# A change to a kernel

A Trainium2 kernel in Tile for eight cores. Each change is traced through the code before it is run; then its result is given, and at the end why.

## The inputs

From the reference program:

~~~python
D_MODEL = 2048
BATCH = 1
SEQ = 256
DEPTH = 1
D_MIX = D_MODEL
ATTN_HEADS = 8
HEAD_DIM = 128
D_ATTN = ATTN_HEADS * HEAD_DIM
SGU_GROUPS = 8
SGU_GROUP_DIM = (D_MIX - D_ATTN) // SGU_GROUPS
D_SGU = SGU_GROUPS * SGU_GROUP_DIM
D_IN = 3 * D_ATTN + 2 * D_SGU
MOBA_BLOCK = 256
MOBA_TOPK = 3
Q_CHUNK = 32
SGU_CHUNK = 128
D_FF = 5632
EPS = 1e-6
NEG_INF = -1e30
kernel_name = 'hymba_moba_sgu_macaron'
_drawn_inputs = setup_float32
def setup_float32(seed: int = 0) -> dict:
    key = jax.random.key(0)
    ks = jax.random.split(key, 20)
    n = lambda k, shape, s: jax.random.normal(k, shape, jnp.float32) * s
    gain = lambda k, shape: 1.0 + 0.05 * jax.random.normal(k, shape, jnp.float32)
    L = DEPTH
    return {
        'x': n(ks[0], (BATCH, SEQ, D_MODEL), 1.0),
        'ffn1_norm': gain(ks[1], (L, D_MODEL)),
        'ffn1_w_gate': n(ks[2], (L, D_MODEL, D_FF), D_MODEL ** -0.5),
        'ffn1_w_up': n(ks[3], (L, D_MODEL, D_FF), D_MODEL ** -0.5),
        'ffn1_w_down': n(ks[4], (L, D_FF, D_MODEL), D_FF ** -0.5),
        'mix_norm': gain(ks[5], (L, D_MODEL)),
        'w_in': n(ks[6], (L, D_MODEL, D_IN), D_MODEL ** -0.5),
        'q_norm': gain(ks[7], (L, HEAD_DIM)),
        'k_norm': gain(ks[8], (L, HEAD_DIM)),
        'sgu_ln_gain': gain(ks[9], (L, D_SGU)),
        'sgu_ln_bias': n(ks[10], (L, D_SGU), 0.02),
        'sgu_w_spatial': n(ks[11], (L, SGU_GROUPS, SGU_CHUNK, SGU_CHUNK), 0.5 * SGU_CHUNK ** -0.5),
        'sgu_b_spatial': 1.0 + 0.1 * jax.random.normal(ks[12], (L, SGU_GROUPS, SGU_CHUNK), jnp.float32),
        'attn_out_gain': gain(ks[13], (L, D_ATTN)),
        'sgu_out_gain': gain(ks[14], (L, D_SGU)),
        'w_out': n(ks[15], (L, D_MIX, D_MODEL), D_MIX ** -0.5),
        'ffn2_norm': gain(ks[16], (L, D_MODEL)),
        'ffn2_w_gate': n(ks[17], (L, D_MODEL, D_FF), D_MODEL ** -0.5),
        'ffn2_w_up': n(ks[18], (L, D_MODEL, D_FF), D_MODEL ** -0.5),
        'ffn2_w_down': n(ks[19], (L, D_FF, D_MODEL), D_FF ** -0.5),
    }
def setup_float32(seed=0):
    import zlib
    import numpy as np
    out = dict(_drawn_inputs(seed))
    spreads = {}
    factors = {'sgu_ln_gain': 7.062, 'sgu_ln_bias': 34.419, 'ffn2_norm': 3.972}
    for name, (base, spread) in spreads.items():
        noise = np.random.default_rng([zlib.crc32(name.encode()), seed]).standard_normal(out[name].shape)
        drawn = base * np.exp(spread * noise) if base else spread * noise
        out[name] = __import__('jax').numpy.asarray(drawn.astype(out[name].dtype))
    for name, factor in factors.items():
        out[name] = (out[name] * factor).astype(out[name].dtype)
    return out
def setup_inputs():
    return {k: jnp.asarray(v).astype(jnp.bfloat16) for k, v in setup_float32(0).items()}
~~~

## The kernel

This version passes the check below.

~~~python
import contextlib
from concourse import bass, mybir
F32 = mybir.dt.float32
BF16 = mybir.dt.bfloat16
ACT = mybir.ActivationFunctionType
ALU = mybir.AluOpType
AX = mybir.AxisListType
SH = ("core_a", "core_b", "hbm")
EPS = 1e-6
NEG = -1e30
D = 2048
FS = 704
CH = ((0, 256), (256, 512), (512, 704))
DEPTH = 5
def input_shard_spec():
    col = (None, None, SH)
    row = (None, SH, None)
    return {
        "ffn1_w_gate": col, "ffn1_w_up": col, "ffn1_w_down": row,
        "ffn2_w_gate": col, "ffn2_w_up": col, "ffn2_w_down": row,
        "sgu_ln_gain": (None, SH), "sgu_ln_bias": (None, SH),
        "sgu_w_spatial": (None, SH, None, None), "sgu_b_spatial": (None, SH, None),
        "attn_out_gain": (None, SH), "sgu_out_gain": (None, SH),
    }
def kernel(tc, ins, outs):
    nc = tc.nc
    out = outs[0]
    groups = [list(range(8))]
    v, s, g, t = nc.vector, nc.scalar, nc.gpsimd, nc.tensor
    with contextlib.ExitStack() as st:
        pool = st.enter_context(tc.sbuf_pool(name="const", bufs=1))
        wp = st.enter_context(tc.sbuf_pool(name="weights", bufs=1))
        work = st.enter_context(tc.sbuf_pool(name="work", bufs=2))
        sm = st.enter_context(tc.sbuf_pool(name="small", bufs=2))
        pb = st.enter_context(tc.psum_pool(name="pb", bufs=1))
        def bank(tag, shape=(128, 512)):
            return pb.tile(list(shape), F32, name=f"bk{tag}", tag=tag)
        ntb = [0]
        def tbank(tag=None):
            ntb[0] += 1
            return pb.tile([128, 4, 128], BF16, name="tb", tag=tag or ("T" if ntb[0] % 2 else "X"))
        E = mybir.EngineType
        st.enter_context(tc.manual_schedule(engines={E.PE, E.SP, E.Activation, E.DVE, E.Pool}))
        ident = pool.tile([128, 128], BF16, name="ident")
        v.memset(ident[:], 1.0)
        g.affine_select(out=ident[:], in_=ident[:], pattern=[[-1, 128]], compare_op=ALU.is_equal, fill=0.0, base=0, channel_multiplier=1)
        one = pool.tile([128, 512], BF16, name="one")
        v.memset(one[:], 1.0)
        mhalf = pool.tile([128, 2], F32, name="mhalf")
        v.memset(mhalf[:], -0.5)
        xs = [[pool.tile([128, 512], BF16, name=f"xs{h}{c}") for c in range(4)] for h in range(2)]
        xv = ins["x"][0].rearrange("(h p) (c f) -> p h c f", p=128, f=512)
        vec1 = pool.tile([16, 128], BF16, name="vec1")
        s.dma_start(out=vec1[:], in_=ins["ffn1_norm"][0].rearrange("(k p) -> k p", p=128))
        s.dma_start(out=xs[1][0][:], in_=xv[:, 1, 0])
        loads, hold = [], []
        def data_dep(d, on):
            tc.add_manual_dep(d.ins, on.ins.name,
                              mybir.DependencyInfo(mybir.DependencyClass.Sync, mybir.DependencyReason.DATA),
                              reason="load order")
        def ld(out_, in_, depth=DEPTH):
            d = nc.sync.dma_start(out=out_, in_=in_)
            while hold:
                data_dep(d, hold.pop())
            if len(loads) >= depth:
                data_dep(d, loads[-depth])
            loads.append(d)
        gu = [wp.tile([128, 2, FS], BF16, name=f"gu{k}") for k in range(16)]
        dn = [wp.tile([128, D], BF16, name=f"dn{k}") for k in range(6)]
        def load_gu(n, k):
            for j, u in enumerate(("gate", "up")):
                yield ld(gu[k][:, j], ins[f"{n}_w_{u}"][0, k * 128:(k + 1) * 128, :], 4 if n == "ffn2" and k < 3 else DEPTH)
        def load_dn(n, k, c):
            r = 128 if k < 5 else 64
            ld(dn[k][0:r, c * 1024:(c + 1) * 1024], ins[f"{n}_w_down"][0, k * 128:k * 128 + r, c * 1024:(c + 1) * 1024], 4)
        def load_ffn2():
            for k in range(16):
                yield from load_gu("ffn2", k)
            for c in range(2):
                for k in range(6):
                    yield load_dn("ffn2", k, c)
        ld(xs[0][0][:], xv[:, 0, 0])
        for k in range(16):
            list(load_gu("ffn1", k))
            if k in (1, 4, 8):
                for h in range(2):
                    ld(xs[h][(k + 2) // 3][:], xv[:, h, (k + 2) // 3])
        for k in range(6):
            for c in range(2):
                load_dn("ffn1", k, c)
        pid = nc.sync.partition_id()
        w1 = [wp.tile([128, 3, 4, 128], BF16, name=f"w1{k}") for k in range(4)]
        w2 = [wp.tile([128, 2, 4, 128], BF16, name=f"w2{k}") for k in range(4)]
        wiv = ins["w_in"][0].rearrange("(k p) (j c) -> p j k c", p=128, j=5)
        for k in range(4):
            for i, j in ((0, 0), (1, 1), (2, 4)):
                ld(w1[k][:, i], wiv[:, j, 4 * k:4 * k + 4, bass.ds(pid * 128, 128)], 4)
        for k in range(4):
            for i, j in ((0, 2), (1, 3)):
                ld(w2[k][:, i], wiv[:, j, 4 * k:4 * k + 4, bass.ds(pid * 128, 128)], 4)
        wo = [wp.tile([128, 4, 256], BF16, name=f"wo{i}") for i in range(4)]
        wov = ins["w_out"][0].rearrange("(k p) (j c) -> p j k c", p=128, j=2)
        for i in range(4):
            for j in range(2):
                ld(wo[i][:, :, j * 128:(j + 1) * 128], wov[:, j, 4 * i:4 * i + 4, bass.ds(pid * 128, 128)], 4)
        aT = [[pool.tile([128, 2, 128], BF16, name=f"aT{h}{i}") for i in range(3)] for h in range(2)]
        for h in range(2):
            v.memset(aT[h][2][64:128, 1], 0.0)
        v.memset(dn[5][64:128, :], 0.0)
        mask = pool.tile([128, 256], BF16, name="mask")
        v.memset(mask[:], 0.0)
        g.affine_select(out=mask[:], in_=mask[:], pattern=[[-1, 256]], compare_op=ALU.is_ge, fill=NEG, base=128, channel_multiplier=1)
        dm = pool.tile([128, 1], F32, name="dm")
        def table(func, after):
            s.activation(out=dm[:], in_=after, func=func)
        table(ACT.Silu, mhalf[:, 0:1])
        pw = bank("X")
        for _ in range(8):
            t.matmul(pw[:], lhsT=one[:, 0:128], rhs=one[:], start=True, stop=True)
        c1 = pool.tile([128, 16], F32, name="c1")
        p = tbank()
        t.transpose(out=p[:, 0, 0:16], in_=vec1[:], identity=ident[0:16, 0:16])
        v.tensor_copy(out=c1[:], in_=p[:, 0, 0:16])
        xT = [[pool.tile([128, 4, 128], BF16, name=f"xT{h}{c}", tag=f"xT{h}{c}") for c in range(4)] for h in range(2)]
        def x_t(h, c):
            p = tbank()
            for i in range(4):
                t.transpose(out=p[:, i], in_=xs[h][c][:, i * 128:(i + 1) * 128], identity=ident[:])
            v.tensor_tensor(out=xT[h][c][:], in0=p[:], in1=c1[:, 4 * c:4 * c + 4].unsqueeze(2).broadcast_to([128, 4, 128]), op=ALU.mult)
        def rsq(out_, in_, eps=EPS):
            v.tensor_scalar(out=out_, in0=in_, scalar1=eps, scalar2=None, op0=ALU.add)
            g.tensor_tensor(out=out_, in0=out_, in1=mhalf[:, 0:out_.shape[1]], op=ALU.pow)
        rs = {}
        xms = [pool.tile([128, 4], F32, name=f"xms{h}") for h in range(2)]
        def x_sq(h, c):
            junk = work.tile([128, 512], BF16, name="junk")
            s.activation(out=junk[:], in_=xs[h][c][:], func=ACT.Square, scale=D ** -0.5, accum_out=xms[h][:, c:c + 1])
        def x_stat(h):
            ms = sm.tile([128, 1], F32, name="ms")
            v.tensor_reduce(out=ms[:], in_=xms[h][:], axis=AX.X, op=ALU.add)
            rs[h] = sm.tile([128, 1], F32, name="rs0")
            rsq(rs[h][:], ms[:])
        def xt(name, shape):
            return [pool.tile(shape, BF16, name=f"{name}{h}") for h in range(2)]
        rs1, ag1, agm, ag2 = xt("rs1", [128, 8, 256]), xt("ag1", [128, 8, 258]), xt("agm", [128, 8, 260]), xt("ag2", [128, 8, 258])
        rs2, agf = ([pool.tile([128, 8, 128], BF16, name=f"{nm}{i}") for i in range(4)] for nm in ("rs2", "agf"))
        bufs = [b for l in (rs1, ag1, agm, ag2, rs2, agf) for b in l]
        cc = st.enter_context(tc.collective(replica_groups=groups, shared_outs=[b[:] for b in bufs], sems=16))
        nsem = [0]
        def xch(dst, src, **kw):
            sem = cc.sems[nsem[0]]
            nsem[0] += 1
            inc = cc.remote_dma_broadcast_einops(dst, src, remote_sem=sem, **kw)
            cc.wait_inc(sem, inc, acquire=[dst])
        def a2a(dst, src):
            xch(dst[:], src[:], rearrange="R p S f -> S p R f")
        def ag(dst, src):
            xch(dst[:], src[:], repeat="R p f -> S p R f")
        def take(it, n):
            last = None
            for _ in range(n):
                e = next(it, it)
                if e is it:
                    break
                last = e
            return last
        def gu_steps(h, lhs, banks):
            for k in range(16):
                for (c0, c1_), b in zip(CH, banks):
                    n = c1_ - c0
                    t.matmul(b[:, 0:2 * n], lhsT=lhs(k), rhs=gu[k][:, :, c0:c1_], start=(k == 0), stop=(k == 15))
                    yield
        def act_pre(h, banks, r):
            a = work.tile([128, FS], BF16, name="a")
            act = work.tile([128, FS], BF16, name="act")
            for (c0, c1_), b in zip(CH, banks):
                n = c1_ - c0
                s.activation(out=a[:, c0:c1_], in_=b[:, 0:n], func=ACT.Silu, scale=r[:])
                v.scalar_tensor_tensor(out=act[:, c0:c1_], in0=b[:, n:2 * n], scalar=r[:], in1=a[:, c0:c1_], op0=ALU.mult, op1=ALU.mult)
            return a, act
        def act_tr(h, act, tag=None):
            for i, (c0, c1_) in enumerate(CH):
                p = tbank(tag)
                t.transpose(out=p[:, 0], in_=act[:, c0:c0 + 128], identity=ident[:])
                m = c1_ - c0 - 128
                t.transpose(out=p[0:m, 1], in_=act[:, c0 + 128:c1_], identity=ident[:])
                if i == 0:
                    s.copy(out=aT[h][0][:], in_=p[:, 0:2])
                elif i == 1:
                    v.tensor_copy(out=aT[h][1][:], in_=p[:, 0:2])
                else:
                    s.copy(out=aT[h][2][:, 0], in_=p[:, 0])
                    s.copy(out=aT[h][2][0:64, 1], in_=p[0:64, 1])
                yield
        def ys_out(ys, n, b):
            o = ys[:, 4 * (n % 2):4 * (n % 2) + 4, (n // 2) * 128:(n // 2) * 128 + 128]
            i = b[:].rearrange("p (r f) -> p r f", r=4)
            if n % 2:
                return s.copy(out=o, in_=i)
            return v.tensor_copy(out=o, in_=i)
        def put_stat(dst, stat):
            v.tensor_copy(out=dst[:, 0:1], in_=stat)
            return v.tensor_tensor(out=dst[:, 1:2], in0=stat, in1=dst[:, 0:1], op=ALU.subtract)
        def gathered_rs(buf, n):
            ms = sm.tile([128, 1], F32, name="gms")
            v.tensor_reduce(out=ms[:], in_=buf[:, :, 256:258], axis=AX.XY, op=ALU.add)
            r = sm.tile([128, 1], F32, name=n)
            rsq(r[:], ms[:])
            return r, ms
        x1 = {}
        def x1_sum(h, tags):
            sq = [work.tile([128, 128], BF16, name=f"sq{j}") for j in range(2)]
            snd = work.tile([128, 258], BF16, name="snd1")
            for j in range(2):
                b = bank(tags[j], (128, 128))
                for r in range(8):
                    t.matmul(b[:], lhsT=rs1[h][:, r, j * 128:(j + 1) * 128], rhs=ident[:], start=(r == 0), stop=False)
                t.matmul(b[:], lhsT=xo2[:, h, j * 128:(j + 1) * 128], rhs=ident[:], start=False, stop=True)
                s.activation(out=sq[j][:], in_=b[:], func=ACT.Square, scale=0.5 * D ** -0.5)
                v.tensor_scalar(out=snd[:, j * 128:(j + 1) * 128], in0=b[:], scalar1=gm[:, j:j + 1], scalar2=None, op0=ALU.mult)
                yield sq, snd
        def x1_send(h, tag, sq, snd):
            b = bank(tag, (128, 1))
            for j in range(2):
                t.matmul(b[:], lhsT=sq[j][:], rhs=one[:, 0:1], start=(j == 0), stop=(j == 1))
            d = put_stat(snd[:, 256:258], b[:])
            ag(ag1[h], snd)
            return d
        def x1_keep(h, tag):
            b = bank(tag, (128, 256))
            for r in range(8):
                t.matmul(b[:], lhsT=ident[:], rhs=rs1[h][:, r], start=(r == 0), stop=False)
                yield
            t.matmul(b[:], lhsT=ident[:], rhs=xo2[:, h], start=False, stop=True)
            x1[h] = pool.tile([128, 256], F32, name=f"x1{h}", tag=f"xT{h}0")
            s.activation(out=x1[h][:], in_=b[:], func=ACT.Copy, scale=0.5)
            yield
        kT = [pool.tile([128, 128], BF16, name=f"kT{h}") for h in range(2)]
        vv = [pool.tile([128, 2, 128], BF16, name=f"vv{h}") for h in range(2)]
        def w_in(h, w, parts):
            ps = [bank(tag, (128, n, 128)) for _, n, tag in parts]
            for k in range(16):
                l = ag1[h][:, k % 8, (k // 8) * 128:(k // 8) * 128 + 128]
                for p, (j, n, _) in zip(ps, parts):
                    t.matmul(p[:], lhsT=l, rhs=w[k // 4][:, j:j + n, k % 4], start=(k == 0), stop=(k == 15))
                yield ps
        CG = 0.044715
        KG = (2 / 3.141592653589793) ** 0.5
        class Mix:
            def __init__(self, h, bs, bg, bo):
                self.h, self.n = h, h + 1
                self.bs, self.bo, self.bg = bs, bo, bg
                self.snd = work.tile([128, 260], BF16, name="msnd")
                self.nst = sm.tile([128, 2], F32, name="mst")
                self.jk = work.tile([128, 128], BF16, name="jk")
            def stat(self):
                h = self.h
                self.r, ms = gathered_rs(ag1[h], "rsm")
                self.em = sm.tile([128, 2], F32, name="em")
                for i, e in enumerate((EPS, 4 * EPS)):
                    v.tensor_scalar(out=self.em[:, i:i + 1], in0=ms[:], scalar1=EPS, scalar2=e, op0=ALU.add, op1=ALU.mult)
                self.rg = sm.tile([128, 1], F32, name="rg")
                v.tensor_scalar(out=self.rg[:], in0=self.r[:], scalar1=CG * KG, scalar2=None, op0=ALU.mult)
            def mask(self):
                n = self.n
                self.ps = bank(self.bs, (128, 256))
                t.matmul(self.ps[:, 0:128 * n], lhsT=ident[:], rhs=mask[:, 256 - 128 * n:256], start=True, stop=False)
            def qk(self, p, pg):
                self.pg = pg
                fs = []
                for j, nm in ((1, "fk"), (0, "fqr")):
                    ms2 = sm.tile([128, 1], F32, name="m" + nm)
                    s.activation(out=self.jk[:], in_=p[:, j], func=ACT.Square, scale=128 ** -0.5, accum_out=ms2[:])
                    f = sm.tile([128, 1], F32, name=nm)
                    v.tensor_scalar(out=f[:], in0=ms2[:], scalar1=self.em[:, 0:1], scalar2=None, op0=ALU.add)
                    g.tensor_tensor(out=f[:], in0=f[:], in1=mhalf[:, 0:1], op=ALU.pow)
                    fs.append(f)
                self.q = work.tile([128, 128], BF16, name="q")
                self.k = work.tile([128, 128], BF16, name="k")
                s.copy(out=self.q[:], in_=p[:, 0])
                v.tensor_scalar(out=self.k[:], in0=p[:, 1], scalar1=fs[0][:], scalar2=None, op0=ALU.mult)
                self.fr = fs[1]
            def fqs(self):
                self.fq = sm.tile([128, 2], F32, name="fq")
                for i, e in enumerate((128 ** -0.5, -(128 ** -0.5))):
                    v.tensor_scalar(out=self.fq[:, i:i + 1], in0=self.fr[:], scalar1=e, scalar2=None, op0=ALU.mult)
            def tq(self):
                self.pq = tbank("T")
                t.transpose(out=self.pq[:, 0], in_=self.q[:], identity=ident[:])
                self.qT = work.tile([128, 128], BF16, name="qT")
                v.tensor_scalar(out=self.qT[:], in0=self.pq[:, 0], scalar1=gqk[:], scalar2=None, op0=ALU.mult)
            def tk(self):
                pk = tbank("X")
                t.transpose(out=pk[:, 0], in_=self.k[:], identity=ident[:])
                s.copy(out=kT[self.h][:], in_=pk[:, 0])
            def score(self):
                n, ps = self.n, self.ps
                for j in range(n):
                    t.matmul(ps[:, j * 128:(j + 1) * 128], lhsT=self.qT[:], rhs=kT[j][:], start=False, stop=(j == n - 1))
            def smax(self):
                n, ps = self.n, self.ps
                mx = sm.tile([128, 1], F32, name="mx")
                v.tensor_reduce(out=mx[:], in_=ps[:, 0:128 * n], axis=AX.X, op=ALU.max)
                self.nm = sm.tile([128, 1], F32, name="nm")
                v.tensor_tensor(out=self.nm[:], in0=mx[:], in1=self.fq[:, 1:2], op=ALU.mult)
            def sexp(self):
                n, ps = self.n, self.ps
                self.pe = work.tile([128, 256], BF16, name="pe")
                self.sx = sm.tile([128, 1], F32, name="sumx")
                s.activation(out=self.pe[:, 0:128 * n], in_=ps[:, 0:128 * n], func=ACT.Exp, scale=self.fq[:, 0:1], bias=self.nm[:], accum_out=self.sx[:])
            def norm(self):
                n, sx = self.n, self.sx
                ri = sm.tile([128, 1], F32, name="ri")
                v.reciprocal(out=ri[:], in_=sx[:])
                v.tensor_scalar(out=self.pe[:, 0:128 * n], in0=self.pe[:, 0:128 * n], scalar1=ri[:], scalar2=None, op0=ALU.mult)
            def tp(self):
                n = self.n
                pp = tbank("T")
                for j in range(n):
                    t.transpose(out=pp[:, j], in_=self.pe[:, j * 128:(j + 1) * 128], identity=ident[:])
                self.pT = work.tile([128, 2, 128], BF16, name="pT")
                v.tensor_copy(out=self.pT[:, 0:n], in_=pp[:, 0:n])
            def gelu(self, p, nm, lin=None):
                z = work.tile([128, 128], F32, name=nm)
                s.activation(out=z[:], in_=p, func=ACT.Square, scale=self.r[:])
                yield z
                v.scalar_tensor_tensor(out=z[:], in0=z[:], scalar=1 / CG, in1=p, op0=ALU.add, op1=ALU.mult)
                yield z
                s.activation(out=z[:], in_=z[:], func=ACT.Tanh, scale=self.rg[:])
                yield z
                v.scalar_tensor_tensor(out=z[:], in0=z[:], scalar=1.0, in1=p if lin is None else lin, op0=ALU.add, op1=ALU.mult)
                yield z
            def gate1(self, n):
                if n:
                    if not hasattr(self, "zg"):
                        self.zg = self.gelu(self.pg[:, 0], "zg")
                    self.z = take(self.zg, n)
            def u1(self, n):
                if not hasattr(self, "zu"):
                    self.zu = self.gelu(self.p2[:, 1], "zu", vv[self.h][:, 1])
                self.uz = take(self.zu, n)
            def gate2(self):
                z = self.z
                bs = sm.tile([128, 6], F32, name="bs")
                v.bn_stats(out=bs[:], in_=z[:])
                self.mv = sm.tile([128, 2], F32, name="mv")
                v.bn_aggr(out=self.mv[:], in_=bs[:])
                self.rl = sm.tile([128, 1], F32, name="rl")
                v.tensor_tensor(out=self.rl[:], in0=self.mv[:, 1:2], in1=self.em[:, 1:2], op=ALU.add)
                g.tensor_tensor(out=self.rl[:], in0=self.rl[:], in1=mhalf[:, 0:1], op=ALU.pow)
            def gate3(self):
                t1 = work.tile([128, 128], F32, name="t1")
                v.scalar_tensor_tensor(out=t1[:], in0=self.z[:], scalar=self.mv[:, 0:1], in1=lng[:, 0], op0=ALU.subtract, op1=ALU.mult)
                self.t1 = t1
            def gate4(self):
                self.gn = work.tile([128, 128], BF16, name="gn")
                v.tensor_scalar(out=self.gn[:], in0=self.t1[:], scalar1=self.rl[:], scalar2=None, op0=ALU.mult)
            def spatial(self):
                pm = bank(self.bg, (128, 128))
                t.matmul(pm[:], lhsT=wsT[:], rhs=lng[:, 1], start=True, stop=False)
                t.matmul(pm[:], lhsT=wsT[:], rhs=self.gn[:], start=False, stop=True)
                self.pm = pm
            def val(self):
                s.activation(out=vv[self.h][:], in_=self.p2[:], func=ACT.Copy, scale=self.r[:])
            def u(self):
                self.sg = work.tile([128, 128], BF16, name="sg")
                v.scalar_tensor_tensor(out=self.sg[:], in0=self.pm[:], scalar=hb[:], in1=self.uz[:], op0=ALU.add, op1=ALU.mult)
            def pv(self):
                n = self.n
                pt, pf = bank(self.bo[0], (128, 128)), bank(self.bo[1], (128, 128))
                for j in range(n):
                    t.matmul(pt[:], lhsT=self.pT[:, j], rhs=vv[j][:, 0], start=(j == 0), stop=(j == n - 1))
                for j in range(n):
                    t.matmul(pf[:], lhsT=vv[j][:, 0], rhs=self.pT[:, j], start=(j == 0), stop=(j == n - 1))
                s.activation(out=self.jk[:], in_=pt[:], func=ACT.Square, scale=1 / 32.0, accum_out=self.nst[:, 0:1])
                v.tensor_scalar(out=self.snd[:, 0:128], in0=pf[:], scalar1=c2[:, 6:7], scalar2=None, op0=ALU.mult)
            def fin(self):
                pg = tbank("X")
                t.transpose(out=pg[:, 0], in_=self.sg[:], identity=ident[:])
                s.activation(out=self.jk[:], in_=self.sg[:], func=ACT.Square, scale=1 / 32.0, accum_out=self.nst[:, 1:2])
                snd = self.snd
                v.tensor_scalar(out=snd[:, 128:256], in0=pg[:, 0], scalar1=c2[:, 7:8], scalar2=None, op0=ALU.mult)
                v.tensor_copy(out=snd[:, 256:258], in_=self.nst[:])
                d = v.tensor_tensor(out=snd[:, 258:260], in0=self.nst[:], in1=snd[:, 256:258], op=ALU.subtract)
                ag(agm[self.h], snd)
                return d
        x2 = {}
        def w_out(h, tag):
            ms = sm.tile([128, 2], F32, name="wms")
            v.tensor_reduce(out=ms[:], in_=agm[h][:, :, 256:260].rearrange("p r (l a) -> p a r l", a=2), axis=AX.XY, op=ALU.add)
            r2 = sm.tile([128, 2], F32, name="wr")
            rsq(r2[:], ms[:])
            pa, ps = bank(tag[0], (128, 256)), bank(tag[1], (128, 256))
            for a, p in enumerate((pa, ps)):
                for r in range(8):
                    k = a * 8 + r
                    t.matmul(p[:], lhsT=agm[h][:, r, a * 128:(a + 1) * 128], rhs=wo[k // 4][:, k % 4], start=(r == 0), stop=(r == 7))
                    if k == 7:
                        tmp = work.tile([128, 256], F32, name="wtmp")
                        v.scalar_tensor_tensor(out=tmp[:], in0=pa[:], scalar=r2[:, 0:1], in1=x1[h][:], op0=ALU.mult, op1=ALU.add)
                    yield
            x2b = work.tile([128, 256], BF16, name="x2b")
            v.scalar_tensor_tensor(out=x2b[:], in0=ps[:], scalar=r2[:, 1:2], in1=tmp[:], op0=ALU.mult, op1=ALU.add)
            nst = sm.tile([128, 1], F32, name="nst")
            j2 = work.tile([128, 256], BF16, name="j2", tag="junk")
            s.activation(out=j2[:], in_=x2b[:], func=ACT.Square, scale=D ** -0.5, accum_out=nst[:])
            yield x2b, nst, tmp, ps, r2
        def x2_keep(h, x2b, nst, tmp, ps, r2):
            x2[h] = pool.tile([128, 256], F32, name=f"x2{h}", tag=f"xT{h}1")
            v.scalar_tensor_tensor(out=x2[h][:], in0=ps[:], scalar=r2[:, 1:2], in1=tmp[:], op0=ALU.mult, op1=ALU.add)
        def x2_send(h, x2b, nst, tmp, ps, r2):
            snd = work.tile([128, 258], BF16, name="snd")
            pn = tbank("T")
            for j in range(2):
                t.transpose(out=pn[:, j], in_=x2b[:, j * 128:(j + 1) * 128], identity=ident[:])
            v.tensor_tensor(out=snd[:, 0:256].rearrange("p (j f) -> p j f", j=2), in0=pn[:, 0:2],
                            in1=c2[:, 2:4].unsqueeze(2).broadcast_to([128, 2, 128]), op=ALU.mult)
            d = put_stat(snd[:, 256:258], nst[:])
            ag(ag2[h], snd)
            return d
        def down_g(h, rhs):
            b = bank(rhs[1])
            for k in range(6):
                t.matmul(b[:], lhsT=aT[h][k // 2][:, k % 2], rhs=rhs[0](dn[k]), start=(k == 0), stop=(k == 5))
                yield b
        def down_n(h, rhs):
            return take(down_g(h, rhs), 6)
        def warm(n, tag="X"):
            b = bank(tag)
            for _ in range(n):
                t.matmul(b[:], lhsT=one[:, 0:128], rhs=one[:], start=True, stop=True)
        bA = [bank(f"A{i}") for i in range(3)]
        bB = [bank(f"B{i}") for i in range(3)]
        sA = gu_steps(0, lambda k: xT[0][k // 4][:, k % 4], bA)
        sB = gu_steps(1, lambda k: xT[1][k // 4][:, k % 4], bB)
        x_t(0, 0)
        x_t(1, 0)
        for k in range(16):
            if k in (3, 7, 11):
                for h in range(2):
                    x_t(h, k // 4 + 1)
            take(sA, 3)
            if k in (1, 5, 9, 13):
                x_sq(0, k // 4)
                x_sq(1, k // 4)
            if k == 13:
                x_stat(0)
                x_stat(1)
            take(sB, 1 + k % 2)
        vec2 = pool.tile([9, 128], BF16, name="vec2")
        gpid = g.partition_id()
        for i, nm in enumerate(("mix_norm", "ffn2_norm")):
            g.dma_start(out=vec2[2 * i:2 * i + 2], in_=ins[nm][0].rearrange("(j c) -> j c", j=2)[:, bass.ds(gpid * 128, 128)])
        for i, nm in enumerate(("q_norm", "k_norm", "attn_out_gain", "sgu_out_gain")):
            g.dma_start(out=vec2[4 + i:5 + i], in_=ins[nm][0:1, :])
        g.dma_start(out=vec2[8:9], in_=ins["sgu_b_spatial"][0, 0:1, :])
        lng = pool.tile([128, 2, 128], BF16, name="lng")
        g.dma_start(out=lng[:, 0], in_=ins["sgu_ln_gain"][0:1, :].broadcast_to([128, 128]))
        g.dma_start(out=lng[:, 1], in_=ins["sgu_ln_bias"][0:1, :].broadcast_to([128, 128]))
        wsp = pool.tile([128, 128], BF16, name="wsp")
        g.dma_start(out=wsp[:], in_=ins["sgu_w_spatial"][0, 0])
        xo = pool.tile([128, 2, 256], BF16, name="xo")
        for j in range(2):
            g.dma_start(out=xo[:, :, j * 128:(j + 1) * 128],
                        in_=ins["x"][0].rearrange("(h p) (j c) -> p h j c", p=128, j=2)[:, :, j, bass.ds(gpid * 128, 128)])
        a, act = act_pre(0, bA, rs[0])
        take(sB, 4)
        for _ in act_tr(0, act):
            take(sB, 1)
        ysA = work.tile([128, 8, 256], BF16, name="ys", tag="ys")
        ysB = work.tile([128, 8, 256], BF16, name="ys", tag="ys")
        dA = [bank(tg) for tg in ("A0", "A1", "A2", "X")]
        for k in range(6):
            for n in range(4):
                t.matmul(dA[n][:], lhsT=aT[0][k // 2][:, k % 2], rhs=dn[k][:, n * 512:(n + 1) * 512], start=(k == 0), stop=(k == 5))
            if k == 4:
                c2 = pool.tile([128, 9], F32, name="c2")
                p = tbank("T")
                t.transpose(out=p[:, 0, 0:9], in_=vec2[:], identity=ident[0:9, 0:9])
                v.tensor_copy(out=c2[:], in_=p[:, 0, 0:9])
                g.affine_select(out=wsp[:], in_=wsp[:], pattern=[[-1, 128]], compare_op=ALU.is_ge, fill=0.0, base=0, channel_multiplier=1)
                wsT = pool.tile([128, 128], BF16, name="wsT")
                t.transpose(out=p[:, 1], in_=wsp[:], identity=ident[:])
                v.tensor_scalar(out=wsT[:], in0=p[:, 1], scalar1=0.5, scalar2=None, op0=ALU.mult)
                gqk = pool.tile([128, 1], F32, name="gqk")
                v.tensor_tensor(out=gqk[:], in0=c2[:, 4:5], in1=c2[:, 5:6], op=ALU.mult)
                hb = pool.tile([128, 1], F32, name="hb")
                v.tensor_scalar(out=hb[:], in0=c2[:, 8:9], scalar1=0.5, scalar2=None, op0=ALU.mult)
                gm = pool.tile([128, 2], F32, name="gm")
                v.tensor_scalar(out=gm[:], in0=c2[:, 0:2], scalar1=0.5, scalar2=None, op0=ALU.mult)
                xo2 = pool.tile([128, 2, 256], BF16, name="xo2")
                v.tensor_scalar(out=xo2[:], in0=xo[:], scalar1=2.0, scalar2=None, op0=ALU.mult)
            take(sB, 1 if k < 5 else 48)
        for n in range(4):
            ys_out(ysA, n, dA[n])
        a2a(rs1[0], ysA)
        a, act = act_pre(1, bB, rs[1])
        sq, snd = take(x1_sum(0, ("A0", "A1")), 2)
        kp = x1_keep(0, "A2")
        take(kp, 4)
        aB = act_tr(1, act, "T")
        take(aB, 1)
        x1_send(0, "A0", sq, snd)
        take(kp, 4)
        take(aB, 1)
        take(kp, 2)
        warm(1, "A1")
        take(aB, 2)
        table(ACT.Exp, a[:, FS - 1:FS])
        warm(1, "A1")
        def cols1(n):
            return lambda w: w[:, n * 512:(n + 1) * 512]
        mA, mB = Mix(0, "A0", "A1", ("A0", "A2")), Mix(1, "B0", "B1", ("B0", "B2"))
        ys_out(ysB, 0, down_n(1, (cols1(0), "B0")))
        mA.stat()
        pqk, pg = take(w_in(0, w1, ((0, 2, "A0"), (2, 1, "A1"))), 16)
        mA.qk(pqk, pg)
        mA.gate1(2)
        d1 = down_g(1, (cols1(1), "B1"))
        take(d1, 5)
        w = w_in(0, w2, ((0, 2, "A2"),))
        mA.tk()
        mA.tq()
        mA.fqs()
        mA.mask()
        mA.gate1(1)
        take(w, 4)
        mA.score()
        mA.smax()
        take(w, 4)
        mA.sexp()
        mA.gate1(1)
        mA.gate2()
        b1 = take(d1, 1)
        take(w, 4)
        mA.gate3()
        mA.norm()
        mA.p2, = take(w, 4)
        mA.u1(1)
        mA.gate4()
        d2 = down_g(1, (cols1(2), "B2"))
        take(d2, 1)
        mA.tp()
        mA.u1(1)
        mA.val()
        mA.spatial()
        take(d2, 2)
        mA.u1(2)
        mA.u()
        mA.pv()
        b2 = take(d2, 3)
        d3 = down_g(1, (cols1(3), "B0"))
        mA.fin()
        ys_out(ysB, 1, b1)
        ys_out(ysB, 2, b2)
        b3 = take(d3, 6)
        hold.append(ys_out(ysB, 3, b3))
        a2a(rs1[1], ysB)
        lf = load_ffn2()
        take(lf, 6)
        warm(2, "B0")
        wA = w_out(0, ("A1", "A2"))
        take(wA, 11)
        xs1 = x1_sum(1, ("B1", "B2"))
        sq, snd = take(xs1, 2)
        take(wA, 3)
        hold.append(x1_send(1, "B0", sq, snd))
        wA = take(wA, 3)
        hold.append(x2_send(0, *wA))
        take(lf, 19)
        x2_keep(0, *wA)
        kp = x1_keep(1, "B1")
        take(kp, 9)
        def l2(h):
            return lambda k: ag2[h][:, k % 8, (k // 8) * 128:(k // 8) * 128 + 128]
        rA, _ = gathered_rs(ag2[0], "rs2")
        bA = [bank(f"A{i}") for i in range(3)]
        sA = gu_steps(0, l2(0), bA)
        mB.stat()
        pqk, pg = take(w_in(1, w1, ((0, 2, "B0"), (2, 1, "B1"))), 16)
        mB.qk(pqk, pg)
        mB.gate1(2)
        w = w_in(1, w2, ((0, 2, "B2"),))
        take(w, 10)
        mB.tk()
        mB.tq()
        mB.fqs()
        mB.mask()
        mB.gate1(1)
        take(w, 2)
        mB.score()
        mB.smax()
        mB.p2, = take(w, 4)
        mB.sexp()
        mB.gate1(1)
        mB.gate2()
        mB.u1(2)
        mB.val()
        take(sA, 9)
        mB.gate3()
        mB.norm()
        mB.u1(1)
        mB.gate4()
        mB.tp()
        mB.u1(1)
        mB.spatial()
        take(sA, 2)
        mB.u()
        mB.pv()
        take(sA, 3)
        hold.append(mB.fin())
        take(lf, 7)
        table(ACT.Silu, mB.pe[:, 0:1])
        take(sA, 12)
        wB = take(w_out(1, ("B0", "B1")), 17)
        take(sA, 4)
        hold.append(x2_send(1, *wB))
        take(lf, 99)
        x2_keep(1, *wB)
        take(sA, 48)
        a, act = act_pre(0, bA, rA)
        aA = act_tr(0, act, "T")
        rB, _ = gathered_rs(ag2[1], "rs2")
        bB = [bank(f"B{i}") for i in range(3)]
        sB = gu_steps(1, l2(1), bB)
        take(sB, 6)
        for _ in range(3):
            take(aA, 1)
            take(sB, 2)
        ov = out[0].rearrange("(h p) (j r f) -> h j p r f", h=2, j=2, r=8)
        def rs_send(i, ys):
            xch(rs2[i][:], ys[:], rearrange="R p S f -> S p R f")
        def fin_sum(i, tag):
            b = bank(tag, (128, 128))
            for r in range(8):
                t.matmul(b[:], lhsT=ident[:], rhs=rs2[i][:, r], start=(r == 0), stop=(r == 7))
            x3 = work.tile([128, 128], BF16, name="x3")
            h, j = i // 2, i % 2
            v.scalar_tensor_tensor(out=x3[:], in0=b[:], scalar=0.5, in1=x2[h][:, j * 128:(j + 1) * 128], op0=ALU.mult, op1=ALU.add)
            xch(agf[i][:], x3[:], repeat="R p f -> S p R f")
            nc.sync.dma_start(out=ov[h, j], in_=agf[i][:])
        def piece():
            return work.tile([128, 8, 128], BF16, name="ysp", tag="ys")
        def put(ys, n, b, eng):
            o = ys[:, 4 * (n % 2):4 * (n % 2) + 4]
            i = b[:].rearrange("p (r f) -> p r f", r=4)
            (s.copy if eng else v.tensor_copy)(out=o, in_=i)
        take(sB, 12)
        ys = piece()
        put(ys, 0, down_n(0, (cols1(0), "A0")), 0)
        put(ys, 1, down_n(0, (cols1(1), "A1")), 1)
        rs_send(0, ys)
        take(sB, 12)
        ys1 = piece()
        put(ys1, 2, down_n(0, (cols1(2), "A2")), 0)
        take(sB, 48)
        a, act = act_pre(1, bB, rB)
        aB = act_tr(1, act, "T")
        d = down_g(0, (cols1(3), "X"))
        take(d, 5)
        take(aB, 1)
        b = take(d, 1)
        fin_sum(0, "A0")
        take(aB, 1)
        put(ys1, 3, b, 0)
        rs_send(1, ys1)
        take(aB, 2)
        ys = piece()
        put(ys, 0, down_n(1, (cols1(0), "B0")), 0)
        put(ys, 1, down_n(1, (cols1(1), "B1")), 1)
        rs_send(2, ys)
        ys = piece()
        fin_sum(1, "A0")
        put(ys, 2, down_n(1, (cols1(2), "B2")), 0)
        fin_sum(2, "A2")
        for q, tg in ((0, "A1"), (1, "X")):
            b = bank(tg, (128, 256))
            for k in range(6):
                t.matmul(b[:], lhsT=aT[1][k // 2][:, k % 2], rhs=dn[k][:, 1536 + q * 256:1792 + q * 256], start=(k == 0), stop=(k == 5))
            o = ys[:, 4 + 2 * q:6 + 2 * q]
            i = b[:].rearrange("p (r f) -> p r f", r=2)
            (v.tensor_copy if q else s.copy)(out=o, in_=i)
        rs_send(3, ys)
        fin_sum(3, "B0")
~~~

## The check

Each version is built for the chip and then run in the instruction-level simulator with its race detector on. The run must end, and the outputs must be finite and agree with the reference within bounds. A version can fail by a data race, a semaphore race, a deadlock, NaN or inf, wrong values, a read of memory that it has not written, or a refusal by the build. The simulator fills memory that was never written with NaN and refuses most reads of bytes that still belong to an earlier tile. Tile gives a tile its slot at its first write; tiles of one tag take their slots in the order in which the code first writes them, while other ready work may be reordered; a deadlock over slots is found when the kernel is built.

## Change 1, to the kernel above

~~~diff
--- before.py
+++ after.py
@@ -100,9 +100,10 @@
                 ld(w2[k][:, i], wiv[:, j, 4 * k:4 * k + 4, bass.ds(pid * 128, 128)], 4)
         wo = [wp.tile([128, 4, 256], BF16, name=f"wo{i}") for i in range(4)]
         wov = ins["w_out"][0].rearrange("(k p) (j c) -> p j k c", p=128, j=2)
-        for i in range(4):
-            for j in range(2):
-                ld(wo[i][:, :, j * 128:(j + 1) * 128], wov[:, j, 4 * i:4 * i + 4, bass.ds(pid * 128, 128)], 4)
+        def load_wo():
+            for i in range(4):
+                for j in range(2):
+                    yield ld(wo[i][:, :, j * 128:(j + 1) * 128], wov[:, j, 4 * i:4 * i + 4, bass.ds(pid * 128, 128)], 4)
         aT = [[pool.tile([128, 2, 128], BF16, name=f"aT{h}{i}") for i in range(3)] for h in range(2)]
         for h in range(2):
             v.memset(aT[h][2][64:128, 1], 0.0)
@@ -496,69 +497,59 @@
         a2a(rs1[0], ysA)
         a, act = act_pre(1, bB, rs[1])
         sq, snd = take(x1_sum(0, ("A0", "A1")), 2)
-        kp = x1_keep(0, "A2")
-        take(kp, 4)
         aB = act_tr(1, act, "T")
         take(aB, 1)
         x1_send(0, "A0", sq, snd)
-        take(kp, 4)
-        take(aB, 1)
-        take(kp, 2)
-        warm(1, "A1")
-        take(aB, 2)
+        take(aB, 3)
         table(ACT.Exp, a[:, FS - 1:FS])
-        warm(1, "A1")
+        kp = x1_keep(0, "X")
         def cols1(n):
             return lambda w: w[:, n * 512:(n + 1) * 512]
         mA, mB = Mix(0, "A0", "A1", ("A0", "A2")), Mix(1, "B0", "B1", ("B0", "B2"))
         ys_out(ysB, 0, down_n(1, (cols1(0), "B0")))
+        ys_out(ysB, 1, down_n(1, (cols1(1), "B1")))
         mA.stat()
         pqk, pg = take(w_in(0, w1, ((0, 2, "A0"), (2, 1, "A1"))), 16)
         mA.qk(pqk, pg)
         mA.gate1(2)
-        d1 = down_g(1, (cols1(1), "B1"))
-        take(d1, 5)
+        ys_out(ysB, 2, down_n(1, (cols1(2), "B2")))
         w = w_in(0, w2, ((0, 2, "A2"),))
         mA.tk()
         mA.tq()
         mA.fqs()
         mA.mask()
         mA.gate1(1)
-        take(w, 4)
+        d3 = down_g(1, (cols1(3), "B0"))
+        take(d3, 3)
         mA.score()
         mA.smax()
-        take(w, 4)
+        b3 = take(d3, 3)
+        lw = load_wo()
+        take(lw, 2)
+        hold.append(ys_out(ysB, 3, b3))
+        a2a(rs1[1], ysB)
         mA.sexp()
         mA.gate1(1)
         mA.gate2()
-        b1 = take(d1, 1)
-        take(w, 4)
+        mA.p2, = take(w, 16)
         mA.gate3()
         mA.norm()
-        mA.p2, = take(w, 4)
         mA.u1(1)
         mA.gate4()
-        d2 = down_g(1, (cols1(2), "B2"))
-        take(d2, 1)
         mA.tp()
         mA.u1(1)
         mA.val()
         mA.spatial()
-        take(d2, 2)
+        take(kp, 3)
         mA.u1(2)
         mA.u()
         mA.pv()
-        b2 = take(d2, 3)
-        d3 = down_g(1, (cols1(3), "B0"))
+        take(kp, 3)
         mA.fin()
-        ys_out(ysB, 1, b1)
-        ys_out(ysB, 2, b2)
-        b3 = take(d3, 6)
-        hold.append(ys_out(ysB, 3, b3))
-        a2a(rs1[1], ysB)
+        take(kp, 4)
+        take(lw, 6)
         lf = load_ffn2()
         take(lf, 6)
-        warm(2, "B0")
         wA = w_out(0, ("A1", "A2"))
         take(wA, 11)
         xs1 = x1_sum(1, ("B1", "B2"))
~~~

### Trace

**Step 1. The hunks in order.**
- `wo` loads: eight `ld` calls become the generator `load_wo`. Touches `wo[0..3]`, the `loads` list and the SP queue.
- `kp = x1_keep(0, "A2")` with its takes of 4, 4 and 2 goes away, along with two `warm(1, "A1")`. `take(aB, 1)` plus `take(aB, 2)` becomes `take(aB, 3)`. `kp = x1_keep(0, "X")` is created later.
- Down-projection pieces 1, 2 and 3 of half 1 move earlier (tags B1, B2, B0), each with its `ys_out`. `a2a(rs1[1], ysB)` moves between `smax` and `sexp`.
- `take(w, 4)` four times becomes `take(w, 16)` after `gate2`.
- `kp` is taken 3, 3 and 4, around `mA.u`, `mA.pv` and `mA.fin`. `lw` is taken 2, then 6. `warm(2, "B0")` goes.

**Step 2. `load_wo`.** Is every `wo` tile written before `w_out` reads it? `take(lw, 2)` runs i=0 with j=0,1, which fills `wo[0]`. `take(lw, 6)` runs i=1, 2, 3, two loads each. Both stand before `wA = w_out(0, ("A1", "A2"))`, the first reader, at `rhs=wo[k // 4][:, k % 4]`. The names, shapes and `pid` are unchanged. `hold.append(ys_out(ysB, 3, b3))` now attaches to the next `ld`, the first of `wo[1]`: a dependency of an SP load on an ACT copy issued earlier (n=3 is odd, so `s.copy`). That copy needs `d3`, which needs `aT[1]` and `dn`, all loaded by entries ahead in the SP queue. The chain points backward only.

**Step 3. `act_tr` for half 1.** `act_tr` yields three times. `take(aB, 1)` gives i=0; `take(aB, 3)` gives i=1, i=2 and then the end of the generator, where `take` breaks. All three `aT[1]` tiles are written before `down_n(1, (cols1(0), "B0"))` reads them. `x1_send(0, "A0", sq, snd)` lies between, on A0, while `aB` uses T. `x1_sum` used A0 and A1, and its readers were emitted already. No bank is shared by an open tile here.

**Step 4. The moved down pieces.** Slots with `bufs=1`:
- Piece 0 on B0, evacuated by `ys_out(ysB, 0, ...)` at once.
- Piece 1 on B1, evacuated at once.
- Piece 2 on B2, evacuated at once.
- Piece 3 on B0: the earlier B0 tile was read by piece 0's `ys_out`, emitted before. Three matmuls k=0..2 precede `mA.score()`, k=3..5 follow `smax`, and `ys_out(ysB, 3, b3)` reads after.

Between the two parts of piece 3 only `score` (A0) and `smax` (DVE) occur, so no other B0 tile asks for the slot. `ysB` has all four pieces written, two each on DVE and ACT, before `a2a(rs1[1], ysB)` in the code. The first receiver-side reader of `rs1[1]` is `x1_sum(1, ...)`, after `xch` with its `acquire=[dst]`. Nothing is missing there.

**Step 5. `w_in` on `w2` and A2.** `w = w_in(...)` only makes a generator; `bank("A2", ...)` runs on its first `next`, in `take(w, 16)`. The sixteenth yield gives a one-element list, which `mA.p2, =` unpacks. The previous A2 tile on that path is `bA[2]`/`dA[2]`, read by `ys_out(ysA, 2, dA[2])`. `pv` later takes A2 again for `pf`, after `u1` (four steps) and `val`, the readers of `p2`. A0 passes from `pqk` (read in `qk`) to the score bank (read last in `sexp`) to `pt`. A1 passes from `pg` (its last read is the fourth gate step, before `gate2`) to `pm`. All of these hand-overs point backward.

**Step 6. `x1_keep(0, "X")`.** Where does its bank open? The body starts at `take(kp, 3)` after `mA.spatial()`. `b = bank(tag, (128, 256))` is tag X; the matmuls r=0,1,2 are issued, r=0 with `start=True`. After `mA.pv()`, `take(kp, 3)` issues r=3,4,5. The earlier X tiles: `pk` of `mA.tk`, read by `s.copy(out=kT[...])`, emitted well before. So the slot is free and `b` takes it at r=0. `pv` itself uses A0 and A2 only.

After six of nine steps, `b` is still open: pending are r=6, r=7, the `xo2` matmul with `stop=True`, and the ACT read `s.activation(out=x1[h][:], in_=b[:], func=ACT.Copy, scale=0.5)`.

**Step 7. What stands before the remaining steps?** The next call is `mA.fin()`, whose first lines are:
`pg = tbank("X")`
`t.transpose(out=pg[:, 0], in_=self.sg[:], identity=ident[:])`
The tag is the same string "X", and the pool is the same `pb`, opened with `bufs=1`. `tbank` and `bank` both call `pb.tile(..., tag=...)`, so the BF16 transpose tile and the F32 bank share one slot.

The transpose is the first write of `pg` and so needs the X slot. The slot is released after all accessors of `b`. Those include r=6, r=7, the `xo2` matmul and the ACT copy, issued only by `take(kp, 4)`, which stands after `mA.fin()`.

**Step 8. Can the order bend?** The kernel enters `tc.manual_schedule(engines={E.PE, E.SP, E.Activation, E.DVE, E.Pool})`, naming PE, so PE work follows the code's order:
1. kp r=0..2
2. `pv` matmuls
3. kp r=3..5
4. `fin`'s transpose into X
5. kp r=6, r=7, `xo2`

Item 4 waits for the release of `b`; the release waits for item 5 and the ACT copy; item 5 sits behind item 4 on PE. The Trainium skill's TensorE page states that matmuls start and complete in program order, and that only LDWEIGHTS is pulled ahead, so the hardware queue cannot break the cycle either. The ACT side adds a second obstacle: the copy into `x1[0]` stands after `fin`'s ACT work in the code.

Would a second slot help? `pb` has eight tags (A0–A2, B0–B2, T, X), one bank each, and the PSUM page of the Trainium skill gives eight banks per partition. There is no spare one, and `bufs=1` fixes it anyway.

In the version before, `x1_keep(0, "A2")` was completed (4+4+2) before any other A2 tile was written, and only A0 and T tiles came between its parts. No such overlap existed on its path.

**Step 9. Remaining places, briefly.** `x1[0]` takes tag `xT00`; its earlier tile `xT[0][0]` was last read by `sA`, long before. `x1[0]` is first read in `w_out` at k=7, after `kp` would finish. `x1_keep(1, "B1")` is unchanged. The removed `warm` calls wrote banks nobody reads, so no wait depended on their values. No new operand breaks an engine rule: the ACT copy reads PSUM and the transposes write PSUM in BF16, as elsewhere.

**Step 10. Forecast.** The one fault found is a cycle over the single X slot: `fin`'s transpose needs X while `x1_keep(0, "X")` holds it with three matmuls and its reader still to come on the same fixed-order engines. It does not depend on timing, and it arises at scheduling, before any data could go wrong. The expected result is a deadlock found when the kernel is built.

Verdict before the run: it deadlocks (chance of passing: 3 in 100).

### Result

The version deadlocked.

~~~text
concourse.bass_interp.DeadlockException: Deadlock detected!
Tile tb_805 (needed by I-806, InstMatmult from kernel.py::380) is waiting for a slot of tag 'X' of pool 'pb' (bufs=1); all of that tag's slots are held by bkX_788.
If the tiles on a line above must be live at the same time, raise bufs= for their tag or give some of them another tag.
Core 0, ins I-808, InstTensorScalarPtr from kernel.py::383 deadlocked waiting for instruction I-806, InstMatmult from kernel.py::380 to complete in instruction I-808
Core 0, ins I-809, InstTensorCopy from kernel.py::384 deadlocked waiting for instruction I-808, InstTensorScalarPtr from kernel.py::383 to start in instruction I-809
Core 0, ins I-810, InstTensorTensor from kernel.py::385 deadlocked waiting for instruction I-809, InstTensorCopy from kernel.py::384 to complete in instruction I-810
Core 0, ins I-811, InstRemoteDMABroadcastHostgenTriggerAnt from kernel.py::154 deadlocked waiting for instruction I-809, InstTensorCopy from kernel.py::384 to complete in instruction I-811
Core 0, ins I-811, InstRemoteDMABroadcastHostgenTriggerAnt from kernel.py::154 deadlocked waiting for instruction I-808, InstTensorScalarPtr from kernel.py::383 to complete in instruction I-811
Core 0, ins I-811, InstRemoteDMABroadcastHostgenTriggerAnt from kernel.py::154 deadlocked waiting for instruction I-810, InstTensorTensor from kernel.py::385 to complete in instruction I-811
Core 0, ins I-812, InstRemoteWaitInc from kernel.py::155 deadlocked waiting for instruction I-811, InstRemoteDMABroadcastHostgenTriggerAnt from kernel.py::154 to complete in instruction I-812
Core 0, ins I-813, InstMatmult from kernel.py::233 deadlocked waiting for instruction I-806, InstMatmult from kernel.py::380 to start in instruction I-813
Core 0, ins I-814, InstMatmult from kernel.py::233 deadlocked waiting for instruction I-813, InstMatmult from kernel.py::233 to start in instruction I-814
Core 0, ins I-815, InstMat
~~~

## Trying a fix

Step 7 found this fault: tb_805 is `pg` of `mA.fin()`, bkX_788 is the open tile of `x1_keep(0, "X")`, and I-806 is the blocked transpose. The message is cut at "InstMat". The repair must finish `kp` first; X is then free and no other bank is needed.

~~~diff
--- before.py
+++ after.py
@@ -546,6 +546,6 @@
         mA.pv()
         take(kp, 3)
+        take(kp, 4)
         mA.fin()
-        take(kp, 4)
         take(lw, 6)
         lf = load_ffn2()
~~~

`take(kp, 4)` issues r=6, r=7, the `xo2` matmul and the ACT copy, so every accessor of the X bank precedes the transpose of `fin` in code order. Those steps need only `rs1[0]`, `xo2` and the slot of `xT[0][0]`, all ready earlier. No tile or byte is added. The remaining risk is a fault elsewhere in the reordered loads and exchanges that the deadlock hid; the other bank hand-overs point backward. Chance of passing: 91 in 100.

The patched version passed the check.

The run confirms the X cycle and, in this order, the moved pieces and `load_wo`; it was not made on a chip. The patch cures the fault for the check. It gives up issuing the last `kp` steps behind `fin`'s transpose, which now waits for the ACT copy out of X. The try's "need only `rs1[0]`, `xo2`" omits `ident`, which was also ready long before. The try's "The repair must finish `kp` first" is too strict: tag B2 is also free over that stretch and could hold the tile of `x1_keep`, but that version was not run.

## Why change 1 failed

A tile that needs the only slot of a tag must not be written ahead of work that the open tile still needs on the same in-order engine. This follows from `bufs=1` and the PE order of `manual_schedule`. Before the change `x1_keep(0, "A2")` held A2, not X, and had ended (4+4+2) before `fin`, so its `tbank("X")` was harmless.

On a chip. The build stops while the instructions are being ordered, so no program exists and nothing reaches a chip.

The trace in hindsight. The forecast was right, by the real cause; steps 6 to 8 decided it. Two side claims are false. Step 2 says `aT[1]` and `dn` are "all loaded by entries ahead in the SP queue"; `dn` is, apart from the rows of `dn[5]` that a memset zeroes, while `aT[1]` is written by the copies in `act_tr` on ACT and DVE and, in its padding rows, by a memset. Step 8 says "The ACT side adds a second obstacle"; the one ACT instruction in `fin` reads `self.sg`, not `pg`, so it does not wait for X, and the PE order alone closes the cycle. The patched version passes with the piece moves and `load_wo` of steps 2 to 5 in place.

To carry over. When a generator that opens a PSUM tile is taken in parts under a manual schedule, list every tile of the same tag that the code first writes between its first part and its last read; with `bufs=1` even one such tile closes a cycle if an access still owed to the open tile must come after that tile's first write, either on the same in-order engine or through a wait between engines.
